# Three-branch gated mixer, layer norms and top-4 mixture of 32 experts

A Trainium2 kernel in Tile, and a series of changes to it. Each change is traced through the code, then its result is given.

The kernel projects 512 tokens of width 1024 through three gated branches, normalises the result, routes each token to 4 of 32 experts, and normalises again. For each expert, TensorE multiplies gathered rows by the weights into PSUM, while ScalarE and VectorE evacuate, activate and scale the results and GpSimd gathers the rows and scatter-adds the outputs into `accd`. Weights stream through a ring of 19 tiles spread over several pools, 12 loads per expert. Rows above 64 of an expert run under runtime `If` blocks, and rows above 192, with the last expert's rows above 64, run in `general`. Tracked tile dependencies order the engines, and the last expert's first 64 rows are added in PSUM on top of the sums read back from `accd`.

## The inputs

The reference program's inputs, by name, type and shape:

~~~text
x: float32 [1, 512, 1024]
w_in: float32 [1, 1024, 9216]
b_in: float32 [1, 9216]
conv_a: float32 [1, 3, 1024]
w_out_a: float32 [1, 1024, 1024]
w_pool: float32 [1, 4, 256, 256]
scale_pool: float32 [1, 1024]
conv_c: float32 [1, 31, 1024]
conv_c_b: float32 [1, 1024]
ln_c_g: float32 [1, 1024]
ln_c_b: float32 [1, 1024]
w_out_c: float32 [1, 1024, 1024]
b_out_c: float32 [1, 1024]
w_o: float32 [1, 1024, 1024]
ln1_g: float32 [1, 1024]
ln1_b: float32 [1, 1024]
w_router: float32 [1, 1024, 32]
b_router: float32 [1, 32]
w_gu: float32 [1, 32, 1024, 2048]
b_gu: float32 [1, 32, 2048]
w_down: float32 [1, 32, 1024, 1024]
b_down: float32 [1, 32, 1024]
ln2_g: float32 [1, 1024]
ln2_b: float32 [1, 1024]
~~~

## The kernel

This version passes the check below. Parts that the changes do not touch are left out, as marked.

~~~python
import math
from collections import deque
from contextlib import ExitStack
import concourse.bass as bass
import concourse.tile as tile
from concourse import mybir
from concourse._compat import with_exitstack
F32 = mybir.dt.float32
F32R = mybir.dt.float32r
BF = mybir.dt.bfloat16
I32 = mybir.dt.int32
U32 = mybir.dt.uint32
AF = mybir.ActivationFunctionType
OP = mybir.AluOpType
AX = mybir.AxisListType
PSUM = bass.MemoryType.PSUM
ENG = mybir.EngineType
D = 1024
T = 512
KT = D // 128
NT = T // 128
E = 32
TOPK = 4
ALPHA = 2.0 ** 0.25
EPS = 1e-5
LIMIT = 7.0
SWA = 1.702
@with_exitstack
def hybrid_kernel(ctx, tc, x, w_in, b_in, conv_a, w_out_a, w_pool, scale_pool, conv_c, conv_c_b,
# ... lines 30 to 35 left out
    def row_bcast(v, n):
        return bass.AP(tensor=v.tensor, offset=v.offset, ap=[[0, 128], [1, n]])
    consts = ctx.enter_context(tc.tile_pool(name="consts", bufs=1))
    wA = ctx.enter_context(tc.tile_pool(name="wA", bufs=4))
    mixB_cm = tc.tile_pool(name="mixB", bufs=1, side="right")
    mixA_cm = tc.tile_pool(name="mixA", bufs=1, side="right")
    split_cm = tc.tile_pool(name="split", bufs=3, side="right")
    ps_cm = tc.tile_pool(name="psm", bufs=1, space=PSUM)
# ... lines 44 to 48 left out
    ident = consts.tile([128, 128], F32, name="ident")
    jp = mixA.tile([128, 128], F32, name="jp")
# ... lines 51 to 53 left out
    warm = mixA.tile([128, 1], F32, name="warm")
# ... lines 55 to 57 left out
    for t in range(NT):
        xt_ = split.tile([128, D], F32, name="xk", tag="wh" if t % 2 else "wl")
        nc.sync.dma_start(xt_, x2[t * 128:(t + 1) * 128, :])
        xk.append(xt_)
    def cols(w, c0, n=256):
        return w.rearrange("(k p) e -> p k e", p=128)[:, :, c0:c0 + n]
    SEC = {n: i * D for i, n in enumerate(("gb", "gc", "h", "p", "ga", "glb", "g0", "g1", "g2"))}
# ... lines 65 to 67 left out
    def want(key, src):
        jobs.append((key, src))
    def win_chunks(names):
        for c in range(0, KT, 2):
            for n in names:
                want((n, c), cols(win, SEC[n] + c * 128))
# ... lines 74 to 89 left out
    def load_next():
        if njob[0] < len(jobs):
            key, src = jobs[njob[0]]
            njob[0] += 1
            if key[0] == "bg":
                t_ = wA.tile([96, 2 * D], F32, name="bgraw", tag="w")
                for q in range(3):
                    nc.sync.dma_start(t_[32 * q:32 * q + 32, :], b_gu[0])
            else:
                t_ = wA.tile([128, 8, 256], F32, name="w", tag="w")
# ... lines 100 to 106 left out
    praw = mixA.tile([128, 4, 128], F32, name="praw")
# ... lines 108 to 126 left out
    wp = psm.tile([128, 4, 128], F32, name="acc", tag="acc", bufs=5)
    for j in range(NWARM):
        nc.tensor.transpose(wp[:, j % 4, :], ident, ident)
    prm = mixA.tile([128, 512], F32, name="prm")
    XHt = mixA.tile([128, KT, T], F32R, name="xh")
    XLt = mixA.tile([128, KT, T], F32R, name="xl")
    XH = [XHt[:, k, :] for k in range(KT)]
    XL = [XLt[:, k, :] for k in range(KT)]
    for t in range(NT):
        ts = slice(t * 128, (t + 1) * 128)
        for kk in range(0, KT, 4):
            p_ = psm.tile([128, 4, 128], F32, name="acc", tag="acc", bufs=5)
# ... lines 139 to 142 left out
    def P(nm, i):
        c = pcol[nm] + i
        return prm[:, c:c + 1]
    def bin_(sec, c):
        return P("b_in", SEC[sec] // 128 + c)
    onesm = mixA.tile([128, 128], F32, name="onesm")
    nc.vector.memset(onesm, 1.0 / D)
    rcnt = mixA.tile([128, 4, 16], F32, name="rcnt")
    tcol = mixA.tile([128, 16], F32, name="tcol")
# ... lines 152 to 156 left out
    identb = consts.tile([128, 128], BF, name="identb")
    nc.vector.tensor_copy(identb, ident)
    identr = consts.tile([128, 128], F32R, name="identr")
    nc.vector.tensor_copy(identr, ident)
    def tmp(name):
        return mixA.tile([128, T], F32, name=name, tag="t", bufs=7)
    def slotb(name, dt=F32):
        return mixB.tile([128, T], dt, name=name, tag="b", bufs=20)
    def slotu(name, dt=F32R):
        return mixA.tile([128, T], dt, name=name, tag="u", bufs=16)
# ... lines 167 to 170 left out
    CC, UAH, UAL, M = {}, {}, {}, {}
    PLH, PLL = {}, {}
    SH, SL = {}, {}
    MH, ML = {}, {}
    st = {}
    def hilo(src, mk, name, eng=None):
        eng = eng or nc.gpsimd
        h_ = mk(name + "h", F32R)
# ... lines 179 to 182 left out
    def post_glb(c, ps):
        s = tmp("sg")
        nc.scalar.activation(s, ps, AF.Sigmoid, bias=bin_("glb", c))
        st["sg", c] = s
    def post_ga(c, ps):
        v = mixA.tile([128, 30 + T], F32, name="v", tag="v", bufs=5)
# ... lines 189 to 198 left out
        def addsum():
            if c == 0:
                st["sum"] = mixA.tile([128, T], F32, name="csum", tag="csum")
# ... lines 202 to 209 left out
                def f():
                    tap0(k)
                    tap(k)
# ... lines 213 to 219 left out
    def ln_tasks():
        def mean():
            pm = psm.tile([128, T], F32, name="stat", tag="stat", bufs=1)
            nc.tensor.matmul(pm, onesm, st["sum"], start=True, stop=True)
            st["pm"] = pm
# ... lines 225 to 227 left out
        def center(c):
            def f():
# ... lines 230 to 232 left out
                if c == 0:
                    st["sq"] = mixA.tile([128, T], F32, name="csq", tag="csum")
# ... lines 235 to 240 left out
        def var():
            pv = psm.tile([128, T], F32, name="stat", tag="stat", bufs=1)
            nc.tensor.matmul(pv, onesm, st["sq"], start=True, stop=True)
            st["pv"] = pv
# ... lines 245 to 247 left out
        def rstd():
            a = tmp("va")
            nc.vector.tensor_scalar(a, st["pv"], EPS, None, op0=OP.add)
            y = mixA.tile([128, T], F32, name="rstd")
# ... lines 252 to 279 left out
    def post_gc(c, ps):
        g = tmp("gc")
        nc.scalar.activation(g, ps, AF.Identity, bias=bin_("gc", c))
        st["gc", c] = g
    def post_h(c, ps):
        u = mixA.tile([128, 2 + T], F32, name="u", tag="ut", bufs=2)
# ... lines 286 to 295 left out
    def post_gb(c, ps):
        a = st.pop(("ca", c))
        nc.vector.scalar_tensor_tensor(a, ps, bin_("gb", c), a, op0=OP.add, op1=OP.mult)
        UAH[c], UAL[c] = hilo(a, slotu, "ua")
    def post_gate(i):
        def f(c, ps):
            s = tmp("sg")
            nc.scalar.activation(s, ps, AF.Sigmoid, bias=bin_(f"g{i}", c))
            st["g", i, c] = s
        return f
    def post_ya(c, ps):
        m = slotb("m")
        nc.vector.tensor_mul(m, ps, st.pop(("g", 0, c)))
        M[c] = m
    def post_p(c, ps):
        g = c // 2
        w = 2 << g
        pt = mixA.tile([128, 16 + T], F32, name="pt", tag="pt", bufs=2)
        nc.gpsimd.memset(pt[:, 0:16], 0.0)
        nc.scalar.activation(pt[:, 16:], ps, AF.Identity, bias=bin_("p", c))
        def f():
            s = pt
            for l in range(g + 1):
                sh = 1 << l
                lo = 2 * sh - 1
                n = mixA.tile([128, 16 + T], F32, name="pw", tag="pw", bufs=2)
# ... lines 322 to 332 left out
    def post_yb(c, ps):
        g = st.pop(("g", 1, c))
        nc.vector.scalar_tensor_tensor(g, ps, P("scale_pool", c), g, op0=OP.mult, op1=OP.mult)
        nc.gpsimd.tensor_add(M[c], M[c], g)
# ... lines 337 to 342 left out
    def wo_split(n, a, pool, tags):
        ch = chunks["wo", n]
        if tags:
            h_, l_ = (pool.tile([128, 4, 256], F32R, name="oh", tag=g) for g in tags)
        else:
            h_, l_ = pool.tile([128, 2, 4, 256], F32R, name="ohl", tag="wb2").rearrange("p a k e -> a p k e")
# ... lines 349 to 371 left out
    def do_split(i):
# ... lines 373 to 387 left out
        h_ = split.tile([128, nk, 128], F32R, name="wh", tag="wh")
        l_ = split.tile([128, nk, 128], F32R, name="wl", tag="wl")
# ... lines 390 to 397 left out
    RHS = {"ya": (UAH, UAL), "yb": (PLH, PLL), "yc": (SH, SL)}
    def do_mm(i):
        kind, c, _ = steps[i]
        h_, l_ = wsp.pop(i)
        ps = psm.tile([128, T], F32, name="acc", tag="acc", bufs=5)
# ... lines 403 to 418 left out
    AHEAD = 2
# ... lines 420 to 422 left out
    for i, (kind, c, post) in enumerate(steps):
# ... lines 424 to 452 left out
        if i == 0:
            pp = psm.tile([128, 512], F32, name="acc", tag="acc", bufs=5)
# ... lines 455 to 478 left out
    rt = ctx.enter_context(tc.tile_pool(name="rt", bufs=1, reuse_waits="tile"))
    wT = ctx.enter_context(tc.tile_pool(name="wT", bufs=4, reuse_waits="tile"))
    wB1, wB2 = (ctx.enter_context(tc.tile_pool(name=n, bufs=4, reuse_waits="tile")) for n in ("wB1", "wB2"))
    tok_cm = tc.tile_pool(name="tok", bufs=1, reuse_waits="tile")
    tok = tok_cm.__enter__()
    psf_cm = tc.tile_pool(name="psf", bufs=1, space=PSUM, reuse_waits="tile")
    psf = psf_cm.__enter__()
    ln = tok
    R01, R23, gb1, misc = [wT.tile([128, 2, D], F32, name="tk", tag="wt") for _ in range(4)]
    zrow = gb1[:, 0, :]
    misc = misc.rearrange("p a d -> p (a d)")
    jp = ln.tile([128, 128], F32, name="jp2")
    onesm = ln.tile([128, 128], F32, name="onesd")
    wr, wc = (misc[:, 256 * i:256 * i + 256].rearrange("p (k e) -> p k e", k=KT) for i in range(2))
    lraw = ln.tile([16, 128], F32, name="lraw")
    R = [(R01, R23)[t // 2][:, t % 2, :] for t in range(NT)]
# ... lines 495 to 497 left out
    brb = ln.tile([128, E], F32, name="brb")
    nc.sync.dma_start(brb, row_bcast(b_router[0], E))
    for t in range(NT):
        nc.sync.dma_start(R[t], x2[t * 128:(t + 1) * 128, :])
    wjobs = []
    for e in range(E):
        for k in range(KT):
            wjobs.append((("gu", e, k), w_gu[0, e, k * 128:(k + 1) * 128, :]))
        for j in range(4):
            wjobs.append((("dn", e, j), w_down[0, e, j * 256:(j + 1) * 256, :].rearrange("(k p) d -> p k d", p=128)))
    W = {}
    wn = [0]
    wpools = [(wB1, "wb1")] * 4 + [(wA, "w")] * 3 + [(wB2, "wb2")] * 2 + [(wA, "w")] + [(wB2, "wb2")] * 2
    RING = 12 + NB3 + 4
    lds, held = [], []
    def wload(n):
        for _ in range(n):
            if wn[0] >= len(wjobs):
                return
            key, src = wjobs[wn[0]]
            pool, tag = wpools[wn[0] % RING]
            shp = [128, 2 * D] if key[0] == "gu" else [128, 2, D]
            t_ = pool.tile(shp, F32, name="w", tag=tag)
            def ld(t_=t_, src=src):
                i = nc.sync.dma_start(t_, src).ins
                if len(lds) >= PACE:
                    tc.add_manual_dep(i, lds[-PACE].name, mybir.DependencyInfo(
                        mybir.DependencyClass.Sync, mybir.DependencyReason.DATA), reason="a few loads under way at a time")
                lds.append(i)
            held.append(ld) if wn[0] >= len(wjobs) - HELD else ld()
            W[key] = t_
            wn[0] += 1
    nc.gpsimd.iota(jp, pattern=[[1, 128]], base=0, channel_multiplier=-1, allow_small_or_imprecise_dtypes=True)
    je = ln.tile([96, E], F32, name="je")
    nc.gpsimd.iota(je, pattern=[[1, E]], base=0, channel_multiplier=-1, allow_small_or_imprecise_dtypes=True)
    pi = ln.tile([128, 5], I32, name="pi")
    nc.gpsimd.iota(pi[:, 0:1], pattern=[[0, 1]], base=0, channel_multiplier=1)
    iote = ln.tile([128, E], F32, name="iote")
    nc.gpsimd.iota(iote, pattern=[[1, E]], base=0, channel_multiplier=0, allow_small_or_imprecise_dtypes=True)
    iots = rt.tile([128, 192], F32, name="iots")
    nc.gpsimd.iota(iots, pattern=[[1, 192]], base=1, channel_multiplier=0, allow_small_or_imprecise_dtypes=True)
# ... lines 539 to 544 left out
    NTOK = T + 128
    x1d = tc.dram_tile([NTOK, D], F32, name="x1d")
    accd = tc.dram_tile([NTOK, D], F32, name="accd")
    repm = rt.tile([64, 2, 128], BF, name="repm")
    before = ln.tile([128, 128], BF, name="before")
    ones = ln.tile([128, 128], BF, name="ones")
    sel = rt.tile([96, E], BF, name="sel")
    bgp = rt.tile([96, 2 * D], BF, name="bgp")
    aux = rt.tile([128, NT, E, 6], BF, name="aux")
    cst = rt.tile([128, 3, 3], F32, name="cst")
    kk = rt.tile([128, 3], F32, name="kk")
    def consts_a():
        nc.vector.tensor_scalar(before, jp, 0.0, None, op0=OP.is_gt)
        nc.vector.memset(ones, 1.0)
        nc.vector.tensor_scalar(repm.rearrange("p u c -> p (u c)"), jr, 0.0, None, op0=OP.is_equal)
        jf = ln.tile([96, 3, E], F32, name="jf")
        for q in range(3):
            nc.vector.tensor_scalar(jf[:, q, :], je, -32.0 * q, None, op0=OP.is_equal)
        nc.vector.tensor_add(jf[:, 0, :], jf[:, 0, :], jf[:, 1, :])
        nc.vector.tensor_add(sel, jf[:, 0, :], jf[:, 2, :])
    def consts_b():
        nc.vector.memset(offx, 0.0)
        nc.vector.memset(offx[:, E - 1:E], 128.0)
        for j, (v, op) in enumerate(((63, OP.bitwise_and), (31, OP.bitwise_and),
                                     (6, OP.logical_shift_right), (5, OP.logical_shift_right))):
            nc.vector.tensor_single_scalar(pi[:, j + 1:j + 2], pi[:, 0:1], v, op=op)
        pf = ln.tile([128, 5], F32, name="pf")
        nc.vector.tensor_copy(pf, pi)
        for u in range(3):
            nc.vector.memset(cst[:, u, 0:2], float(1 << u))
            nc.vector.tensor_scalar(kk[:, u:u + 1], pf[:, u:u + 1], float(T), float(1 << u), op0=OP.add, op1=OP.mult)
        nc.vector.tensor_scalar(cst[:, :, 2], kk, -1.0, None, op0=OP.mult)
        nc.vector.tensor_add(kk[:, 1:3], kk[:, 1:3], pf[:, 3:5])
        for t in range(NT):
            nc.vector.memset(aux[:, t, :, 0], 128.0 * t)
        nc.vector.tensor_copy(aux[:, :, :, 1], pf[:, 0:1, None].to_broadcast([128, NT, E]))
        nc.vector.memset(aux[:, :, :, 2], 1.0)
    def bias_parts(step):
        lo = 32 * step
        if step == 0:
            st["bt"] = split.tile([96, 2 * D], BF, name="bt", tag="wh")
# ... lines 586 to 592 left out
    def wo_mm(n, t, mid=None):
        ts = slice(t * 128, (t + 1) * 128)
        ps = psf.tile([128, 256], F32, name="acc", tag="acc", bufs=3)
        for k in range(KT):
            if k == 4 and mid:
                mid()
            h_, l_ = hs[n, k // 4]
            nc.tensor.matmul(ps, MH[k][:, ts], h_[:, k % 4, :], start=k == 0, stop=False)
            nc.tensor.matmul(ps, ML[k][:, ts], h_[:, k % 4, :], start=False, stop=False)
            nc.tensor.matmul(ps, MH[k][:, ts], l_[:, k % 4, :], start=False, stop=k == KT - 1)
        sl = R[t][:, n * 256:(n + 1) * 256]
        nc.vector.scalar_tensor_tensor(sl, sl, ALPHA, ps, op0=OP.mult, op1=OP.add)
        if n == 0:
            bst[t] = ln.tile([128, 4, 6], F32, name="bst", bufs=4)
        nc.vector.bn_stats(bst[t][:, n, :], sl)
    bst, Q, MK, RT, LP = {}, {}, {}, {}, {}
    nrt = [0]
    posa = rt.tile([128, NT, E], F32, name="posa")
    cnt = rt.tile([1, E], I32, name="cnt")
    cnx = rt.tile([1, E], I32, name="cnx")
    cmx = rt.tile([1, 1], I32, name="cmx")
    offx = rt.tile([128, E], F32, name="offx")
    lnc = ln.tile([128, 16], F32, name="lnc")
    wsum = ln.tile([128, 2, E], F32, name="wsum")
    L0 = ln.tile([128, NT, E], F32, name="l0")
    v8 = ln.tile([128, NT, 8], F32, name="v8")
    oh = misc[:, 512:1024].rearrange("p (t j e) -> p t j e", t=NT, j=TOPK)
    gd = ln.tile([128, NT, E], F32, name="gd")
    def router_prep(step):
        if step == 0:
            lps = psf.tile([128, 16], F32, name="lnp", tag="rtp", bufs=2)
            nc.tensor.transpose(lps, lraw, ident[0:16, 0:16])
            nc.vector.tensor_copy(lnc, lps)
            nc.vector.tensor_tensor(wc, wr, lnc[:, 0:8, None].to_broadcast([128, KT, E]), op=OP.mult)
            nc.vector.tensor_tensor(wr, wr, lnc[:, 8:16, None].to_broadcast([128, KT, E]), op=OP.mult)
            for i, w in enumerate((wc, wr)):
                nc.vector.tensor_reduce(wsum[:, i, :], w.rearrange("p k e -> p e k"), axis=AX.X, op=OP.add)
        else:
            mp = psf.tile([128, 2, E], F32, name="wmean", tag="rtp", bufs=2)
# ... lines 632 to 634 left out
    def rsq_a(mv, pool):
        q = pool.tile([128, 4], F32, name="rsq", bufs=2)
# ... lines 637 to 645 left out
    def ln_a(t):
        mv = ln.tile([128, 2], F32, name="mv", bufs=2)
        nc.vector.bn_aggr(mv, bst.pop(t))
        Q[t] = rsq_a(mv, ln), mv
    def ln_b(t):
        rsq_b(*Q[t])
# ... lines 652 to 665 left out
    def acc_init(t):
        nc.scalar.activation(R[t], R[t], AF.Copy, scale=ALPHA)
        nc.gpsimd.dma_start(accd[t * 128:(t + 1) * 128, :], R[t])
    def tr_r(t, k0, n=4):
        p_ = psf.tile([128, n, 128], F32, name="rtp", tag="rtp", bufs=2)
        for j in range(n):
            nc.tensor.transpose(p_[:, j, :], R[t][:, (k0 + j) * 128:(k0 + j + 1) * 128], ident)
        q = 1024 + 512 * (nrt[0] % 2)
        nrt[0] += 1
        xt_ = misc[:, q:q + 128 * n].rearrange("p (n c) -> p n c", n=n)
        nc.scalar.activation(xt_, p_, AF.Copy)
        RT[t, k0] = xt_
    def lg_mm(t, k0, n=4):
        xt_ = RT.pop((t, k0))
        if k0 in (0, 4):
            LP[t] = psf.tile([128, E], F32, name="lg", tag="lg", bufs=2)
        for j in range(n):
            k = k0 + j
            nc.tensor.matmul(LP[t], xt_[:, j, :], wc[:, k, :], start=k in (0, 4), stop=k in (3, 7))
        if k0 == 0:
            nc.vector.tensor_copy(L0[:, t, :], LP.pop(t))
    def route_a(t):
        rs = Q[t][0][:, 1:2]
        lg = ln.tile([128, E], F32, name="lgs", bufs=2)
        nc.vector.scalar_tensor_tensor(lg, L0[:, t, :], rs, brb, op0=OP.mult, op1=OP.add)
        nc.vector.scalar_tensor_tensor(lg, LP.pop(t), rs, lg, op0=OP.mult, op1=OP.add)
        i8 = ln.tile([128, 8], U32, name="i8", bufs=2)
        nc.vector.max_with_indices(v8[:, t, :], i8, lg)
        fi = ln.tile([128, TOPK], F32, name="fi", bufs=2)
        nc.vector.tensor_copy(fi, i8[:, 0:TOPK])
        nc.vector.tensor_tensor(oh[:, t], iote[:, None, :].to_broadcast([128, TOPK, E]),
                                fi[:, :, None].to_broadcast([128, TOPK, E]), op=OP.is_equal)
        mk = ln.tile([128, E], F32, name="mk", bufs=2)
        nc.vector.tensor_reduce(mk, oh[:, t].rearrange("p j e -> p e j"), axis=AX.X, op=OP.add)
        mb = ln.tile([128, E], BF, name=f"mb{t}")
        nc.vector.tensor_copy(mb, mk)
        MK[t] = mb
    def route_b(t):
        pp_ = psf.tile([128, 2, E], F32, name="pos", tag="pos", bufs=1)
        for q in range(t):
            nc.tensor.matmul(pp_[:, 0, :], ones, MK[q], start=q == 0, stop=False)
        nc.tensor.matmul(pp_[:, 0, :], before, MK[t], start=t == 0, stop=True)
        if t == NT - 1:
            for q in range(NT):
                nc.tensor.matmul(pp_[:, 1, :], ones, MK[q], start=q == 0, stop=q == NT - 1)
        nc.vector.scalar_tensor_tensor(posa[:, t, :], pp_[:, 0, :], 1.0, MK[t], op0=OP.add, op1=OP.mult)
        if t == NT - 1:
            nc.vector.tensor_copy(cnt, pp_[0:1, 1, :])
            nc.vector.tensor_copy(cnx, cnt)
            nc.vector.tensor_scalar(cnx[:, E - 1:E], cnt[:, E - 1:E], 128.0, None, op0=OP.add)
            nc.vector.tensor_reduce(cmx, cnx, axis=AX.X, op=OP.max)
    def gates():
        d = ln.tile([128, NT, TOPK], F32, name="gdif")
        nc.vector.tensor_tensor(d, v8[:, :, 0:TOPK], v8[:, :, 0:1].to_broadcast([128, NT, TOPK]), op=OP.subtract)
        ex = ln.tile([128, NT, TOPK], F32, name="gex")
        nc.scalar.activation(ex, d, AF.Exp)
        nc.scalar.activation(wrm, wrm, AF.Sigmoid)
        sm = ln.tile([128, NT], F32, name="gsum")
        nc.vector.tensor_reduce(sm, ex, axis=AX.X, op=OP.add)
        nc.vector.reciprocal(sm, sm)
        nc.vector.tensor_tensor(ex, ex, sm[:, :, None].to_broadcast([128, NT, TOPK]), op=OP.mult)
        nc.vector.tensor_tensor(oh, oh, ex[:, :, :, None].to_broadcast([128, NT, TOPK, E]), op=OP.mult)
        nc.vector.tensor_reduce(gd, oh.rearrange("p t j e -> p t e j"), axis=AX.X, op=OP.add)
        nc.vector.tensor_copy(aux[:, :, :, 3], gd)
        gr = ln.tile([128, NT, E], F32, name="gr")
        nc.vector.tensor_sub(gr, gd, aux[:, :, :, 3])
        nc.vector.tensor_copy(aux[:, :, :, 4], gr)
        nc.vector.tensor_sub(aux[:, :, :, 5], gr, aux[:, :, :, 4])
    wrm = ln.tile([128, 1], F32, name="wrm")
    def split_wo(n):
        for a in range(2):
            wo_split(n, a, *((split, ("wh", "wl")) if n == 3 else (wB2, None)))
        chunks.pop(("wo", n))
# ... lines 739 to 792 left out
    moe = ctx.enter_context(tc.tile_pool(name="moe", bufs=1, side="right", reuse_waits="tile"))
    wB3 = ctx.enter_context(tc.tile_pool(name="wB3", bufs=NB3, side="right", reuse_waits="tile"))
# ... lines 795 to 805 left out
    XGb = [moe.tile([128, D], F32, name=f"xg{q}") for q in range(2)]
# ... lines 807 to 814 left out
    def prep_s(e):
        S = moe.tile([128, NT, 192], BF, name="S", bufs=2)
        for t in range(NT):
            one_hot(S, 0, 192, posa[:, t, e:e + 1], t)
        SL_[e] = S
    def finish_idx(ix, sums, c, k):
        p, n = sums.shape[0], sums.shape[1:-1]
        m = math.prod(n)
        f = moe.tile([128, m, 3], F32, name=f"ixf{m}", bufs=2)[0:p]
        r = moe.tile([128, m], F32, name=f"ixr{m}", bufs=2)[0:p]
# ... lines 825 to 833 left out
    def gather(dst, rows, ix):
        nc.gpsimd.indirect_dma_start(out=dst, out_offset=None, in_=rows,
                                     in_offset=bass.IndirectOffsetOnAxis(ap=ix, axis=0))
    def scatter(rows, ix, src):
        nc.gpsimd.indirect_dma_start(out=rows, out_offset=bass.IndirectOffsetOnAxis(ap=ix, axis=0),
                                     in_=src, in_offset=None, compute_op=OP.add)
    def pool_count(e):
        return nc.values_load(cnt[0:1, e:e + 1], engines=[ENG.Pool], min_val=0, max_val=T)
    def by_rows(e, f, many=True):
        n = pool_count(e)
        def pick(lo, hi):
# ... lines 845 to 852 left out
    IX, GA = slice(0, 3), slice(3, 6)
    def prep_a(e, cs=slice(0, 6)):
        S = SL_[e]
        ip = pse.tile([64, 3, 6], F32, name="ip", tag="tr")
        for g in range(3):
            for t in range(NT):
                nc.tensor.matmul(ip[:, g, cs], S[:, t, 64 * g:64 * g + 64], aux[:, t, e, cs], start=t == 0, stop=t == NT - 1)
        if e not in EV:
            EV[e] = moe.tile([64, 3, 6], BF, name="ev", bufs=LEAD)
            IXF[e] = moe.tile([64, 1], I32, name="ixw", bufs=LEAD)
            IXH[e] = moe.tile([64, 1], I32, name="ixh", bufs=LEAD + 2)
            IDX[e] = moe.tile([128, 6], I32, name="ix", bufs=LEAD + 2)
            GATE[e] = moe.tile([128, 6], F32, name="ga", bufs=LEAD + 2)
        if cs is not GA:
            finish_idx(IXF[e], ip[:, 0:1, 0:3], cst[0:64, 0:1, :], kk[0:64, 0:1])
        nc.vector.tensor_copy(EV[e][:, :, cs], ip[:, :, cs])
        if cs is not GA:
            by_rows(e, lambda n: gather(XGb[e % 2][0:n, :], x1rows[0], IXF[e][0:n, :]))
    def more_sums(ev, cs, us=(0, 1)):
        G = ev.shape[1]
        ip = pse.tile([128, G, len(us), 6], F32, name="ipr", tag="tr")
        for g in range(G):
            for i, u in enumerate(us):
                nc.tensor.matmul(ip[:, g, i, cs], repm[:, u, :], ev[:, g, cs], start=True, stop=True)
        return ip
    def prep_b(e, cs=slice(0, 6)):
        ip = more_sums(EV[e], cs)
        if cs is not GA:
            finish_idx(IDX[e].rearrange("p (g u) -> p g u", u=2), ip[:, :, :, 0:3],
                       cst[:, None, 1:3, :].to_broadcast([128, 3, 2, 3]), kk[:, None, 1:3].to_broadcast([128, 3, 2]))
            nc.vector.tensor_scalar(IXH[e], IDX[e][0:64, 0:1], 1.0, None, op0=OP.add)
        if cs is not IX:
            nc.vector.tensor_reduce(GATE[e].rearrange("p (g u) -> p g u", u=2), ip[:, :, :, 3:6], axis=AX.X, op=OP.add)
    def hint(label, rv, n=64):
        tc.mark_branch_hint_location(label, hint=(rv > n), engines=[ENG.PE])
    def by_more(rv, f, label=None):
        with tc.If(rv > 64, label=label):
            with tc.If(rv > 96) as c:
                f(1, 1)
            with c.Else():
                f(1, 2)
            with tc.If(rv > 128):
                with tc.If(rv > 160) as c:
                    f(2, 1)
                with c.Else():
                    f(2, 2)
    def prep_6(e):
        XG6[e] = [moe.tile([128, D // 2], F32, name="xg6", bufs=2) for _ in range(2)]
        by_more(pool_count(e), lambda g, u: gather(XG6[e][g - 1][:, 0:D >> u], x1rows[u], IDX[e][:, 2 * g + u - 1:2 * g + u]))
    def transp4(src, n=4):
        p_ = pse.tile([128, n, 128], F32, name="tr", tag="tr")
# ... lines 904 to 906 left out
    def prep_t(e):
        xg = XGb[e % 2]
        p_ = pse.tile([128, KT, 64], F32, name="trx", tag="tr")
        for k in range(KT):
            nc.tensor.transpose(p_[:, k, :], xg[0:64, k * 128:(k + 1) * 128], ident[0:64, 0:64])
        XT[e] = moe.tile([128, KT, 64], F32, name="xt", bufs=2)
        nc.scalar.activation(XT[e], p_, AF.Copy)
    UNITS = [("gu", k, a) for k in range(4) for a in range(2)]
    UNITS += [("gu", k, 0) for k in range(4, 8)] + [("gu", k, 1) for k in range(4, 8)]
    UNITS += [("dn", k, 0) for k in range(KT)]
    NU = len(UNITS)
    LAST = [("gu", k, a) for k in range(KT) for a in range(2)] + UNITS[16:]
    def act_chunk(a, h):
        g = moe.tile([128, 256], F32, name="ag", bufs=2)
        s = moe.tile([128, 256], F32, name="as", bufs=2)
# ... lines 922 to 933 left out
        def part(self, p_, i):
            return p_[self.m * i:self.m * i + self.m, :]
        def gu_bias(self, hp, b):
            for i in range(self.n):
                c = 512 * (self.n * b + i)
                nc.tensor.matmul(self.part(hp, i), self.sel, bgp[:, c:c + 512], start=True, stop=False)
# ... lines 940 to 948 left out
    class More(Group):
        def __init__(self, e, u, ix, ga, x, p, **w):
            super().__init__(e, u, **w)
            self.u, self.ix, self.ga, self.x, self.p = u, ix, ga, x, p
        def transp(self, v):
            return transp4(lambda j: v[:, j * 128:(j + 1) * 128], KT // self.n)
        def blocks(self, v):
            j_ = KT // self.n
            return v[:, 0:128 * j_].rearrange("p (j c) -> p j c", j=j_)
        def gu(self):
            xT = self.blocks(self.x)
            j_ = KT // self.n
            nc.scalar.activation(xT, self.transp(self.x), AF.Copy)
            for b in range(4 // self.n):
                hp = pse.tile([128, 512], F32, name="gu6", tag="tr")
                self.gu_bias(hp, b)
                for k in range(KT):
                    i = k // j_
                    self.gu_mm(hp, b, k, xT[:, k % j_, self.m * i:self.m * i + self.m], False, k == KT - 1)
                act_chunk(self.p[:, 0, 256 * b:256 * b + 256], hp)
        def down(self):
            aT = self.blocks(self.p[:, 1, :])
            nc.scalar.activation(aT, self.transp(self.p[:, 0, :]), AF.Copy)
            dp = pse.tile([128, self.w], F32, name="dp6", tag="tr")
            for k in range(KT):
                self.dn_mm(dp, k, aT)
            y = self.p[:, 0, 0:self.w]
            nc.scalar.activation(y, dp, AF.Copy, scale=self.ga)
            scatter(accrows[self.u], self.ix, y)
    def gu_unit(e, j):
        kind, k, a = (UNITS if e < E - 1 else LAST)[j]
        if k == 0:
            HP[e, a] = pse.tile([128, 512], F32, name="gu", tag="gu", bufs=4)
            MAIN[e].gu_bias(HP[e, a], a)
        MAIN[e].gu_mm(HP[e, a], a, k, XT[e][:, k, :], False, k == KT - 1)
    def act(e, a):
        if a == 0:
            ACT_[e] = moe2.tile([128, 2, 256], F32, name="aa")
        act_chunk(ACT_[e][:, a, :], HP.pop((e, a)))
    def act_t(e, a):
        if a == 0:
            AT[e] = moe2.tile([128, 4, 128], F32, name="at")
        p_ = transp4(lambda j: ACT_[e][:, a, j * 128:(j + 1) * 128], 2)
        nc.scalar.activation(AT[e][:, 2 * a:2 * a + 2, :], p_, AF.Copy)
    def dn_unit(e, j):
        k = UNITS[j][1]
        if k == 0:
            DP[e] = pse.tile([128, 512], F32, name="dn", tag="dn")
        MAIN[e].dn_mm(DP[e], k, AT[e])
    def finish(e):
        y = moe.tile([128, 512], F32, name="y", bufs=2)
        nc.scalar.activation(y, DP.pop(e), AF.Copy, scale=GATE[e][:, 0:1])
        def put(n):
            if n == 64:
                return scatter(accrows[1], IDX[e][:, 0:1], y)
            scatter(accrows[1], IDX[e][0:n, 0:1], y[0:n, :])
            scatter(accrows[1], IXH[e][0:n, :], y[64:64 + n, :])
        by_rows(e, put, e < E - 2)
    ENGS = [ENG.PE, ENG.Activation, ENG.DVE, ENG.Pool]
    psf_cm.__exit__(None, None, None)
    pse = ctx.enter_context(tc.tile_pool(name="pse", bufs=2, space=PSUM, reuse_waits="tile"))
# ... lines 1010 to 1021 left out
    wrm2 = moe.tile([128, 1], F32, name="wrm2")
# ... lines 1023 to 1027 left out
    MAIN, MORE = {}, {}
    def branch_gu(e, rv):
        xg = XG6.pop(e)
        pa = [moe.tile([128, 2, 512], F32, name="pa6", bufs=2) for _ in range(2)]
        for g in (1, 2):
            for u in (1, 2):
                c = 2 * g + u - 1
                MORE[e, g, u] = More(e, u, IDX[e][:, c:c + 1], GATE[e][:, c:c + 1], xg[g - 1], pa[g - 1])
        by_more(rv, lambda g, u: MORE[e, g, u].gu(), f"gu_{e}")
        hint(f"dn_{e}", rv)
        wload(8)
    def branch_dn(e, rv):
        by_more(rv, lambda g, u: MORE.pop((e, g, u)).down(), f"dn_{e}")
    nring = [len(wjobs)]
    def ring(shape, dt, name):
        pool, tag = wpools[nring[0] % RING]
        nring[0] += 1
        return pool.tile(shape, dt, name=name, tag=tag)
    FT, FS, GW, FP, LT = [], [], [], [[None, None] for _ in range(NT)], {}
    def last_loads():
        GW.extend(ring([128, 2 * D], F32, "gw") for _ in range(3))
        FS.extend(ring([128, 2, D], F32R, "fs") for _ in range(4))
        FT.extend(GW[q].rearrange("p (t d) -> p t d", t=2) for q in range(2))
        load_sum(nc.sync)
        for q in range(3):
            nc.sync.dma_start(GW[2][32 * q:32 * q + 32, 0:D], b_down[0])
        for ld in held:
            ld()
    def load_sum(eng):
        for q in range(2):
            eng.dma_start(FT[q], accd[256 * q:256 * q + 256, :].rearrange("(t p) d -> p t d", p=128))
    def last_gates():
        b3 = ring([128, 2 * D], F32R, "b3")
        LT["b3"] = b3[:, 0:D]
        LT["gt"], LT["so"] = (b3[:, D + 512 * i:D + 512 * i + 512].rearrange("p (t c) -> p t c", t=NT) for i in range(2))
        LT["ys"] = ring([128, 2, 512], F32R, "ys")
        gs = moe.tile([128, NT, E], F32, name="gs", tag="ag", bufs=2)
        hi = moe.tile([128, NT, E], F32R, name="gh", tag="as", bufs=2)
        g3 = GW[2][:, D:D + NT * 96].rearrange("p (t c) -> p t c", t=NT)
        nc.vector.tensor_reduce(gs, aux[:, :, :, 3:6], axis=AX.X, op=OP.add)
        nc.vector.tensor_copy(hi, gs)
        nc.vector.tensor_copy(g3[:, :, 0:32], hi.bitcast(F32))
        nc.vector.tensor_sub(g3[:, :, 32:64], gs, hi.bitcast(F32))
        nc.vector.tensor_copy(g3[:, :, 64:96], gs)
        p_ = pse.tile([128, 4, 128], F32, name="gT", tag="tr")
        for t in range(NT):
            nc.tensor.transpose(p_[0:96, t, :], g3[:, t, :], ident)
        nc.scalar.activation(LT["gt"][0:96], p_[0:96], AF.Copy)
        p_ = pse.tile([128, 4, 128], F32, name="sT", tag="tr")
        for t in range(NT):
            for q in range(2):
                nc.tensor.matmul(p_[64 * q:64 * q + 64, t, :], SL_[E - 1][:, t, 0:64], identb, start=True, stop=True)
        nc.scalar.activation(LT["so"], p_, AF.Copy)
    def last_bias():
        raw, b3 = GW[2][:, 0:D], LT["b3"]
        nc.scalar.activation(b3[0:96, :], raw[0:96, :], AF.Copy)
        nc.gpsimd.tensor_sub(b3[64:96, :], raw[64:96, :], b3[64:96, :].bitcast(F32))
    def split_sum(t, h_eng, l_eng):
        f = FT[t // 2][:, t % 2, :]
        h_, l_ = LT["f", t] = [v[:, t % 2, :] for v in FS[t // 2 * 2:t // 2 * 2 + 2]]
        if h_eng is nc.scalar:
            nc.scalar.activation(h_, f, AF.Copy)
        else:
            h_eng.tensor_copy(h_, f)
        l_eng.tensor_sub(l_, f, h_.bitcast(F32))
    def last_sum(t, q, tag, bufs=2):
        if FP[t][q] is None:
            FP[t][q] = pse.tile([128, 512], F32, name="fp", tag=tag, bufs=bufs)
        p_ = FP[t][q]
        d = slice(512 * q, 512 * q + 512)
        nc.tensor.matmul(p_, LT["gt"][0:96, t, :], LT["b3"][0:96, d], start=True, stop=False)
        for v in LT["f", t]:
            nc.tensor.matmul(p_, identr, v[:, d], start=False, stop=False)
    def split_sums():
        for t in range(NT):
            split_sum(t, nc.scalar, nc.gpsimd if t == LSP else nc.vector)
    def sums(t, again=False):
        for q in range(2):
            if again:
                nc.tensor.matmul(FP[t][q], LT["gt"][0:96, t, :], LT["b3"][0:96, 0:512], start=False, stop=True)
            last_sum(t, q, *(("gu", 4) if t < 2 else ("tr", 2)))
    def last_y(t):
        for y in LT["y"]:
            for q in range(2):
                p = slice(64 * q, 64 * q + 64)
                nc.tensor.matmul(FP[t][q], LT["so"][p, t, :], y[p, :], start=False, stop=y is LT["y"][1])
    def general():
        with tc.For_i(0, E, 1) as ei:
            pc = moe.tile([128, NT], F32, name="pc")
            nc.vector.tensor_tensor(pc, posa[:, :, bass.ds(ei, 1)].rearrange("p t o -> p (t o)"),
                                    offx[:, bass.ds(ei, 1)].to_broadcast([128, NT]), op=OP.add)
            ax = moe.tile([128, NT, 6], BF, name="ax")
            nc.vector.tensor_copy(ax, aux[:, :, bass.ds(ei, 1), :].rearrange("p t o c -> p t (o c)"))
            sc = moe.tile([96, 64], BF, name="sc")
            nc.vector.tensor_copy(sc, sel[:, bass.ds(ei, 1)].to_broadcast([96, 64]))
            cn = moe.tile([1, 1], I32, name="cn")
            nc.vector.tensor_copy(cn, cnx[:, bass.ds(ei, 1)])
            rv = nc.values_load(cn[0:1, 0:1], min_val=0, max_val=T + 128)
            with tc.If(rv > 192):
                dw = [GW[k // 2][:, k % 2 * D:k % 2 * D + D] for k in range(KT)]
                pa = GW[KT][:, 0:D].rearrange("p (a c) -> p a c", a=2)
                xg = GW[KT][:, D:D + 512]
                def rest(u):
                    with tc.If(rv > 64 * u):
                        S = moe.tile([128, NT, 64], BF, name="Sx")
                        for t in range(NT):
                            one_hot(S, 128, 64, pc[:, t:t + 1], t, 64.0 * (u - 2))
                        ip = pse.tile([64, 6], F32, name="ipx", tag="tr")
                        for t in range(NT):
                            nc.tensor.matmul(ip, S[:, t, :], ax[:, t, :], start=t == 0, stop=t == NT - 1)
                        ev = moe.tile([64, 1, 6], BF, name="evx", bufs=2)
                        nc.vector.tensor_copy(ev[:, 0, :], ip)
                        ip = more_sums(ev, slice(0, 6), (0,))
                        ix = moe.tile([128, 1], I32, name="ixx", bufs=2)
                        finish_idx(ix, ip[:, :, 0, 0:3], cst[:, 1:2, :], kk[:, 1:2])
                        ga = moe.tile([128, 1], F32, name="gax", bufs=2)
                        nc.vector.tensor_reduce(ga, ip[:, :, 0, 3:6], axis=AX.X, op=OP.add)
                        gather(xg, x1rows[1], ix[:, 0:1])
                        m = More(None, 1, ix[:, 0:1], ga[:, 0:1], xg, pa, gw=lambda k: GW[k], dw=lambda k: dw[k], bias=sc)
                        for k in range(KT):
                            nc.scalar.dma_start(GW[k], w_gu[0, bass.ds(ei, 1), k * 128:(k + 1) * 128, :]
                                              .rearrange("o p d -> p (o d)"))
                        m.gu()
                        for k in range(KT):
                            nc.scalar.dma_start(dw[k], w_down[0, bass.ds(ei, 1), k * 128:(k + 1) * 128, :]
                                              .rearrange("o p d -> p (o d)"))
                        m.down()
                        if u + 1 < T // 64 + 2:
                            rest(u + 1)
                rest(3)
    g2b, b2b = XGb
    def load_ln2():
        nc.gpsimd.dma_start(g2b, row_bcast(ln2_g[0], D))
        nc.gpsimd.dma_start(b2b, row_bcast(ln2_b[0], D))
    prev = None
    for e in range(E):
        rv = nc.values_load(cnt[0:1, e:e + 1], engines=ENGS, min_val=0, max_val=T)
        MAIN[e] = Group(e, 1)
        last = e == E - 1
        for j in range(NU):
            (gu_unit if j < 16 else dn_unit)(e, j)
            if j == 0 and e:
                finish(e - 1)
            if j == (0 if last else BC):
                if e:
                    branch_dn(*prev)
                    if last:
                        last_loads()
                    else:
                        wload(4)
                if last:
                    hint("rest", cmax, 192)
                else:
                    hint(f"gu_{e}", rv)
            if e == 0:
                if j == 0:
# ... lines 1184 to 1186 left out
                    moe2 = ctx.enter_context(tc.tile_pool(name="moe2", bufs=1, reuse_waits="tile"))
# ... lines 1188 to 1194 left out
                if j == 4:
                    prep_s(2)
            if j == (14 if last else 11):
                act(e, 0)
            if j == 15:
                if last:
                    GW.extend(ring([128, 2 * D], F32, "gw") for _ in range(KT + 1 - len(GW)))
                    act_t(e, 0)
                    act(e, 1)
                else:
                    act(e, 1)
                    branch_gu(e, rv)
                    act_t(e, 0)
                    if e + 1 < E - 1:
                        prep_6(e + 1)
# ... lines 1210 to 1212 left out
                    if e + 3 < E:
                        prep_s(e + 3)
            if j == TQ and not last:
                act_t(e, 1)
            if j == PB and e + 2 < E:
                prep_b(e + 2)
            if last:
                if j == 8:
                    last_gates()
                if j == BJ:
                    last_bias()
                    split_sums()
                if j == SJ:
                    sums(0)
                if j == 17:
                    act_t(e, 1)
                    with tc.If(cmax > 192, label="rest"):
                        general()
                        load_sum(nc.scalar)
                        split_sums()
                        sums(0, again=True)
                    nc.scalar.activation(wrm2, wrm2, AF.Sqrt)
                    sums(1)
                if j == 19:
                    sums(2)
                if j == 21:
                    last_sum(3, 0, "dn", 2)
        prev = e, rv
        if e == E - 2:
            load_ln2()
            cmax = nc.values_load(cmx[0:1, 0:1], min_val=0, max_val=T + 128)
    e = E - 1
    yh, yl = LT["ys"][:, 0, :], LT["ys"][:, 1, :]
    ga = GATE[e][:, 0:1]
    nc.scalar.activation(yh, DP[e], AF.Copy, scale=ga)
    nc.vector.scalar_tensor_tensor(yl, DP[e], ga, yh.bitcast(F32), op0=OP.mult, op1=OP.subtract)
    LT["y"] = yh, yl
    for t in range(NT):
        if t == NT - 1:
            last_sum(t, 1, "dn", 2)
        last_y(t)
    F = [FT[t // 2][:, t % 2, :] for t in range(NT)]
    bs = rt.tile([128, NT, 2, 6], F32, name="bs2")
    mv = rt.tile([128, NT, 2], F32, name="mv2")
    qs = rt.tile([128, 5, NT], F32, name="rsq2")
    def stats2(t):
        for q in range(2):
            nc.vector.bn_stats(bs[:, t, q, :], FP[t][q])
        nc.vector.bn_aggr(mv[:, t, :], bs[:, t])
    def rsq2_a(g):
        nc.vector.tensor_scalar(qs[:, 0, g], mv[:, g, 1], EPS, None, op0=OP.add)
        nc.scalar.activation(qs[:, 1, g], qs[:, 0, g], AF.Sqrt)
# ... lines 1265 to 1284 left out
    def store(t, d):
        nc.sync.dma_start(out2[t * 128:(t + 1) * 128, d], F[t][:, d])
# ... lines 1287 to 1307 left out
PSPL = 384
PS2 = (512, 448, 384, 320)
NB3 = 3
LEAD = 3
PACE = 3
HELD = 6
SJ = 15
BJ = 11
BC = 3
TQ = 18
PB = 19
LSP = 3
STEP = 8
NRM = 4.0
POOLK = (("ga", 0), ("yb", 0), ("p", 1))
NWARM = 14
_INS = ["x", "w_in", "b_in", "conv_a", "w_out_a", "w_pool", "scale_pool", "conv_c", "conv_c_b", "ln_c_g", "ln_c_b",
        "w_out_c", "b_out_c", "w_o", "ln1_g", "ln1_b", "w_router", "b_router", "w_gu", "b_gu", "w_down", "b_down",
        "ln2_g", "ln2_b"]
def kernel(**inputs):
# ... lines 1328 to 1332 left out
    for name in _INS:
        a = _np.ascontiguousarray(inputs[name])
        arrays[f"in_{name}_dram"] = a
        args.append(nc.dram_tensor(f"in_{name}_dram", a.shape, mybir.dt.from_np(a.dtype),
                                   kind="ExternalInput").ap())
    args.append(nc.dram_tensor("out_0_dram", (1, T, D), F32, kind="ExternalOutput").ap())
# ... lines 1339 to 1343 left out
~~~

## The check

Each version is built for the chip and then run in the instruction-level simulator with its race detector on. The run must end, and the outputs must be finite and agree with the reference within bounds. A version can fail by a data race (a PSUM bank conflict among them), a semaphore race, a deadlock, NaN or inf, wrong values, a read of memory that it has not written, or a refusal by the build. The simulator fills memory that was never written with NaN and refuses most reads of bytes that still belong to an earlier tile. Tile gives a tile its slot at its first write; tiles of one tag take their slots in the order in which the code first writes them, while other ready work may be reordered; a deadlock over slots is found when the kernel is built.

## Change 1, to the kernel above

~~~diff
--- before.py
+++ after.py
@@ -509,7 +509,7 @@
     wn = [0]
     wpools = [(wB1, "wb1")] * 4 + [(wA, "w")] * 3 + [(wB2, "wb2")] * 2 + [(wA, "w")] + [(wB2, "wb2")] * 2
     RING = 12 + NB3 + 4
-    lds, held = [], []
+    lds = []
     def wload(n):
         for _ in range(n):
             if wn[0] >= len(wjobs):
@@ -524,7 +524,7 @@
                     tc.add_manual_dep(i, lds[-PACE].name, mybir.DependencyInfo(
                         mybir.DependencyClass.Sync, mybir.DependencyReason.DATA), reason="a few loads under way at a time")
                 lds.append(i)
-            held.append(ld) if wn[0] >= len(wjobs) - HELD else ld()
+            ld()
             W[key] = t_
             wn[0] += 1
     nc.gpsimd.iota(jp, pattern=[[1, 128]], base=0, channel_multiplier=-1, allow_small_or_imprecise_dtypes=True)
@@ -605,7 +605,7 @@
         if n == 0:
             bst[t] = ln.tile([128, 4, 6], F32, name="bst", bufs=4)
         nc.vector.bn_stats(bst[t][:, n, :], sl)
-    bst, Q, MK, RT, LP = {}, {}, {}, {}, {}
+    bst, Q, MK, RT, LP = {}, {}, {}, {}, []
     nrt = [0]
     posa = rt.tile([128, NT, E], F32, name="posa")
     cnt = rt.tile([1, E], I32, name="cnt")
@@ -614,7 +614,6 @@
     offx = rt.tile([128, E], F32, name="offx")
     lnc = ln.tile([128, 16], F32, name="lnc")
     wsum = ln.tile([128, 2, E], F32, name="wsum")
-    L0 = ln.tile([128, NT, E], F32, name="l0")
     v8 = ln.tile([128, NT, 8], F32, name="v8")
     oh = misc[:, 512:1024].rearrange("p (t j e) -> p t j e", t=NT, j=TOPK)
     gd = ln.tile([128, NT, E], F32, name="gd")
@@ -677,28 +676,22 @@
         RT[t, k0] = xt_
     def lg_mm(t, k0, n=4):
         xt_ = RT.pop((t, k0))
-        if k0 in (0, 4):
-            LP[t] = psf.tile([128, E], F32, name="lg", tag="lg", bufs=2)
+        if not LP:
+            LP.append(psf.tile([128, NT, 2, E], F32, name="lg", tag="lg", bufs=1))
         for j in range(n):
             k = k0 + j
-            nc.tensor.matmul(LP[t], xt_[:, j, :], wc[:, k, :], start=k in (0, 4), stop=k in (3, 7))
-        if k0 == 0:
-            nc.vector.tensor_copy(L0[:, t, :], LP.pop(t))
+            nc.tensor.matmul(LP[0][:, t, k // 4, :], xt_[:, j, :], wc[:, k, :], start=k in (0, 4), stop=k in (3, 7))
     def route_a(t):
         rs = Q[t][0][:, 1:2]
         lg = ln.tile([128, E], F32, name="lgs", bufs=2)
-        nc.vector.scalar_tensor_tensor(lg, L0[:, t, :], rs, brb, op0=OP.mult, op1=OP.add)
-        nc.vector.scalar_tensor_tensor(lg, LP.pop(t), rs, lg, op0=OP.mult, op1=OP.add)
+        nc.vector.scalar_tensor_tensor(lg, LP[0][:, t, 0, :], rs, brb, op0=OP.mult, op1=OP.add)
+        nc.vector.scalar_tensor_tensor(lg, LP[0][:, t, 1, :], rs, lg, op0=OP.mult, op1=OP.add)
         i8 = ln.tile([128, 8], U32, name="i8", bufs=2)
         nc.vector.max_with_indices(v8[:, t, :], i8, lg)
-        fi = ln.tile([128, TOPK], F32, name="fi", bufs=2)
-        nc.vector.tensor_copy(fi, i8[:, 0:TOPK])
         nc.vector.tensor_tensor(oh[:, t], iote[:, None, :].to_broadcast([128, TOPK, E]),
-                                fi[:, :, None].to_broadcast([128, TOPK, E]), op=OP.is_equal)
-        mk = ln.tile([128, E], F32, name="mk", bufs=2)
-        nc.vector.tensor_reduce(mk, oh[:, t].rearrange("p j e -> p e j"), axis=AX.X, op=OP.add)
+                                i8[:, 0:TOPK, None].to_broadcast([128, TOPK, E]), op=OP.is_equal)
         mb = ln.tile([128, E], BF, name=f"mb{t}")
-        nc.vector.tensor_copy(mb, mk)
+        nc.vector.tensor_reduce(mb, oh[:, t].rearrange("p j e -> p e j"), axis=AX.X, op=OP.max)
         MK[t] = mb
     def route_b(t):
         pp_ = psf.tile([128, 2, E], F32, name="pos", tag="pos", bufs=1)
@@ -1048,11 +1041,9 @@
         GW.extend(ring([128, 2 * D], F32, "gw") for _ in range(3))
         FS.extend(ring([128, 2, D], F32R, "fs") for _ in range(4))
         FT.extend(GW[q].rearrange("p (t d) -> p t d", t=2) for q in range(2))
-        load_sum(nc.sync)
         for q in range(3):
-            nc.sync.dma_start(GW[2][32 * q:32 * q + 32, 0:D], b_down[0])
-        for ld in held:
-            ld()
+            nc.gpsimd.dma_start(GW[2][32 * q:32 * q + 32, 0:D], b_down[0])
+        load_sum(nc.gpsimd)
     def load_sum(eng):
         for q in range(2):
             eng.dma_start(FT[q], accd[256 * q:256 * q + 256, :].rearrange("(t p) d -> p t d", p=128))
@@ -1202,9 +1193,9 @@
                     act_t(e, 0)
                     act(e, 1)
                 else:
-                    act(e, 1)
                     branch_gu(e, rv)
                     act_t(e, 0)
+                    act(e, 1)
                     if e + 1 < E - 1:
                         prep_6(e + 1)
                     prep_t(e + 1)
@@ -1219,21 +1210,19 @@
             if last:
                 if j == 8:
                     last_gates()
-                if j == BJ:
-                    last_bias()
-                    split_sums()
-                if j == SJ:
-                    sums(0)
                 if j == 17:
                     act_t(e, 1)
+                    last_bias()
                     with tc.If(cmax > 192, label="rest"):
                         general()
                         load_sum(nc.scalar)
-                        split_sums()
-                        sums(0, again=True)
+                    split_sums()
                     nc.scalar.activation(wrm2, wrm2, AF.Sqrt)
+                if j == 18:
+                    sums(0)
+                if j == 19:
                     sums(1)
-                if j == 19:
+                if j == 20:
                     sums(2)
                 if j == 21:
                     last_sum(3, 0, "dn", 2)
@@ -1310,9 +1299,6 @@
 NB3 = 3
 LEAD = 3
 PACE = 3
-HELD = 6
-SJ = 15
-BJ = 11
 BC = 3
 TQ = 18
 PB = 19
~~~

The change gathers all router logits in one `LP` tile, issues every weight load immediately, puts `last_loads` on `nc.gpsimd`, moves `branch_gu` before `act(e, 1)`, and runs `last_bias`, `split_sums` and `sums` later. Two things are to be checked: whether each accumulation group in `LP[0]` finishes before another `start` in its bank, and whether `split_sums` reads final `accd` sums and `last_bias` reads `GW[2]` before `general` overwrites it.

`LP[0]` holds 4 × 2 × 32 fp32 values, 1,024 bytes per partition, so its eight groups share one 2 KiB bank. A call of `lg_mm` at its `n=4` issues `k0` to `k0 + 3`: the first matmul starts (`k` is 0 or 4) and the fourth stops (`k` is 3 or 7). The Trainium skill's PSUM page states that a start clears the bank's written bits, not its data, and that matmuls complete in program order. Tracked dependencies keep the accesses to one bank in code order, so each group is closed before the next start, and finished sums stay readable for `route_a`.

At e = 31, j = 0, `finish(e - 1)` and `branch_dn(*prev)` issue their scatters before `last_loads` reads `accd`, and the dependency on `accd` orders them. At j = 17 `last_bias()` copies `GW[2]` into `b3`, a separate ring tile, ahead of the `If`, so the write of `GW[2]` in `general` waits for that read. When the branch is taken, `load_sum(nc.scalar)` refills `FT` after `general`. The single `split_sums()` follows the `If`, and `sums(0)` to `sums(2)` follow at j = 18 to 20, so both paths use final contents.

Verdict: it passes the check.

Result: the version passed the check.

## Change 2, on top of change 1

~~~diff
--- before.py
+++ after.py
@@ -509,7 +509,7 @@
     wn = [0]
     wpools = [(wB1, "wb1")] * 4 + [(wA, "w")] * 3 + [(wB2, "wb2")] * 2 + [(wA, "w")] + [(wB2, "wb2")] * 2
     RING = 12 + NB3 + 4
-    lds = []
+    lds, held = [], []
     def wload(n):
         for _ in range(n):
             if wn[0] >= len(wjobs):
@@ -524,7 +524,7 @@
                     tc.add_manual_dep(i, lds[-PACE].name, mybir.DependencyInfo(
                         mybir.DependencyClass.Sync, mybir.DependencyReason.DATA), reason="a few loads under way at a time")
                 lds.append(i)
-            ld()
+            held.append(ld) if wn[0] >= len(wjobs) - HELD else ld()
             W[key] = t_
             wn[0] += 1
     nc.gpsimd.iota(jp, pattern=[[1, 128]], base=0, channel_multiplier=-1, allow_small_or_imprecise_dtypes=True)
@@ -1041,9 +1041,11 @@
         GW.extend(ring([128, 2 * D], F32, "gw") for _ in range(3))
         FS.extend(ring([128, 2, D], F32R, "fs") for _ in range(4))
         FT.extend(GW[q].rearrange("p (t d) -> p t d", t=2) for q in range(2))
+        load_sum(nc.sync)
         for q in range(3):
-            nc.gpsimd.dma_start(GW[2][32 * q:32 * q + 32, 0:D], b_down[0])
-        load_sum(nc.gpsimd)
+            nc.sync.dma_start(GW[2][32 * q:32 * q + 32, 0:D], b_down[0])
+        for ld in held:
+            ld()
     def load_sum(eng):
         for q in range(2):
             eng.dma_start(FT[q], accd[256 * q:256 * q + 256, :].rearrange("(t p) d -> p t d", p=128))
@@ -1210,19 +1212,21 @@
             if last:
                 if j == 8:
                     last_gates()
+                if j == BJ:
+                    last_bias()
+                    split_sums()
+                if j == SJ:
+                    sums(0)
                 if j == 17:
                     act_t(e, 1)
-                    last_bias()
                     with tc.If(cmax > 192, label="rest"):
                         general()
                         load_sum(nc.scalar)
-                    split_sums()
+                        split_sums()
+                        sums(0, again=True)
                     nc.scalar.activation(wrm2, wrm2, AF.Sqrt)
-                if j == 18:
-                    sums(0)
+                    sums(1)
                 if j == 19:
-                    sums(1)
-                if j == 20:
                     sums(2)
                 if j == 21:
                     last_sum(3, 0, "dn", 2)
@@ -1299,6 +1303,9 @@
 NB3 = 3
 LEAD = 3
 PACE = 3
+HELD = 6
+SJ = 15
+BJ = 11
 BC = 3
 TQ = 18
 PB = 19
~~~

The change defers the final `HELD` weight loads to `last_loads`, returns its loads to `nc.sync`, and runs `last_bias`, `split_sums` and `sums(0)` early, repeating the latter two under `cmax > 192`. Two things are to be checked: whether the `held` tiles get their slots and data before `gu_unit` and `dn_unit` read them, and whether `sums(0, again=True)` rebuilds `FP[0]` from the reloaded `FT` alone.

There are 384 jobs, 12 per expert, and `HELD = 6` defers jobs 378 to 383: gate-up chunks 6 and 7 and the four down chunks of expert 31. `last_loads` issues them at e = 31, j = 0. `LAST` first reads chunk 6 at j = 12, and `dn_unit` begins at j = 16, so each load precedes its reads. With `RING` at 19, their ring positions last held jobs 359 to 364, of experts 29 and 30, whose final readers end at e = 30, j = 15. `load_sum(nc.sync)`, issued first, needs the scatters up to expert 30's and the slots of `GW`, which expert 30's weights leave; none of these needs a held tile.

`sums(0)` at j = 15 opens `FP[0][q]`, a full bank of 512 fp32 columns, and leaves it open. Under the `If`, `load_sum(nc.scalar)` refills `FT` and `split_sums()` rewrites the splits. The `again` matmul closes the group with `stop=True`; `last_sum` then starts over the same 512 columns and 128 partitions, overwriting the old sum and the extra product. `gt` and `b3` are untouched by `general`. `last_y` closes the group on either path.

Verdict: it passes the check.

Result: the version passed the check.

## Change 3, to the kernel above

~~~diff
--- before.py
+++ after.py
@@ -563,8 +563,6 @@
         nc.vector.tensor_add(jf[:, 0, :], jf[:, 0, :], jf[:, 1, :])
         nc.vector.tensor_add(sel, jf[:, 0, :], jf[:, 2, :])
     def consts_b():
-        nc.vector.memset(offx, 0.0)
-        nc.vector.memset(offx[:, E - 1:E], 128.0)
         for j, (v, op) in enumerate(((63, OP.bitwise_and), (31, OP.bitwise_and),
                                      (6, OP.logical_shift_right), (5, OP.logical_shift_right))):
             nc.vector.tensor_single_scalar(pi[:, j + 1:j + 2], pi[:, 0:1], v, op=op)
@@ -609,9 +607,7 @@
     nrt = [0]
     posa = rt.tile([128, NT, E], F32, name="posa")
     cnt = rt.tile([1, E], I32, name="cnt")
-    cnx = rt.tile([1, E], I32, name="cnx")
-    cmx = rt.tile([1, 1], I32, name="cmx")
-    offx = rt.tile([128, E], F32, name="offx")
+    cmx = rt.tile([1, 2], I32, name="cmx")
     lnc = ln.tile([128, 16], F32, name="lnc")
     wsum = ln.tile([128, 2, E], F32, name="wsum")
     L0 = ln.tile([128, NT, E], F32, name="l0")
@@ -711,9 +707,9 @@
         nc.vector.scalar_tensor_tensor(posa[:, t, :], pp_[:, 0, :], 1.0, MK[t], op0=OP.add, op1=OP.mult)
         if t == NT - 1:
             nc.vector.tensor_copy(cnt, pp_[0:1, 1, :])
-            nc.vector.tensor_copy(cnx, cnt)
-            nc.vector.tensor_scalar(cnx[:, E - 1:E], cnt[:, E - 1:E], 128.0, None, op0=OP.add)
-            nc.vector.tensor_reduce(cmx, cnx, axis=AX.X, op=OP.max)
+            nc.vector.tensor_reduce(cmx[:, 0:1], cnt, axis=AX.X, op=OP.max)
+            nc.vector.tensor_scalar(cmx[:, 1:2], cmx[:, 0:1], -128.0, None, op0=OP.add)
+            nc.vector.tensor_tensor(cmx[:, 1:2], cmx[:, 1:2], cnt[:, E - 1:E], op=OP.max)
     def gates():
         d = ln.tile([128, NT, TOPK], F32, name="gdif")
         nc.vector.tensor_tensor(d, v8[:, :, 0:TOPK], v8[:, :, 0:1].to_broadcast([128, NT, TOPK]), op=OP.subtract)
@@ -883,8 +879,8 @@
             nc.vector.tensor_scalar(IXH[e], IDX[e][0:64, 0:1], 1.0, None, op0=OP.add)
         if cs is not IX:
             nc.vector.tensor_reduce(GATE[e].rearrange("p (g u) -> p g u", u=2), ip[:, :, :, 3:6], axis=AX.X, op=OP.add)
-    def hint(label, rv, n=64):
-        tc.mark_branch_hint_location(label, hint=(rv > n), engines=[ENG.PE])
+    def hint(label, rv):
+        tc.mark_branch_hint_location(label, hint=(rv > 64), engines=[ENG.PE])
     def by_more(rv, f, label=None):
         with tc.If(rv > 64, label=label):
             with tc.If(rv > 96) as c:
@@ -1034,10 +1030,13 @@
                 c = 2 * g + u - 1
                 MORE[e, g, u] = More(e, u, IDX[e][:, c:c + 1], GATE[e][:, c:c + 1], xg[g - 1], pa[g - 1])
         by_more(rv, lambda g, u: MORE[e, g, u].gu(), f"gu_{e}")
-        hint(f"dn_{e}", rv)
+        if e < E - 1:
+            hint(f"dn_{e}", rv)
+        else:
+            hint("rest", mx)
         wload(8)
     def branch_dn(e, rv):
-        by_more(rv, lambda g, u: MORE.pop((e, g, u)).down(), f"dn_{e}")
+        by_more(rv, lambda g, u: MORE.pop((e, g, u)).down(), f"dn_{e}" if e < E - 1 else None)
     nring = [len(wjobs)]
     def ring(shape, dt, name):
         pool, tag = wpools[nring[0] % RING]
@@ -1114,15 +1113,14 @@
     def general():
         with tc.For_i(0, E, 1) as ei:
             pc = moe.tile([128, NT], F32, name="pc")
-            nc.vector.tensor_tensor(pc, posa[:, :, bass.ds(ei, 1)].rearrange("p t o -> p (t o)"),
-                                    offx[:, bass.ds(ei, 1)].to_broadcast([128, NT]), op=OP.add)
+            nc.vector.tensor_copy(pc, posa[:, :, bass.ds(ei, 1)].rearrange("p t o -> p (t o)"))
             ax = moe.tile([128, NT, 6], BF, name="ax")
             nc.vector.tensor_copy(ax, aux[:, :, bass.ds(ei, 1), :].rearrange("p t o c -> p t (o c)"))
             sc = moe.tile([96, 64], BF, name="sc")
             nc.vector.tensor_copy(sc, sel[:, bass.ds(ei, 1)].to_broadcast([96, 64]))
             cn = moe.tile([1, 1], I32, name="cn")
-            nc.vector.tensor_copy(cn, cnx[:, bass.ds(ei, 1)])
-            rv = nc.values_load(cn[0:1, 0:1], min_val=0, max_val=T + 128)
+            nc.vector.tensor_copy(cn, cnt[:, bass.ds(ei, 1)])
+            rv = nc.values_load(cn[0:1, 0:1], min_val=0, max_val=T)
             with tc.If(rv > 192):
                 dw = [GW[k // 2][:, k % 2 * D:k % 2 * D + D] for k in range(KT)]
                 pa = GW[KT][:, 0:D].rearrange("p (a c) -> p a c", a=2)
@@ -1152,7 +1150,7 @@
                             nc.scalar.dma_start(dw[k], w_down[0, bass.ds(ei, 1), k * 128:(k + 1) * 128, :]
                                               .rearrange("o p d -> p (o d)"))
                         m.down()
-                        if u + 1 < T // 64 + 2:
+                        if u + 1 < T // 64:
                             rest(u + 1)
                 rest(3)
     g2b, b2b = XGb
@@ -1168,17 +1166,14 @@
             (gu_unit if j < 16 else dn_unit)(e, j)
             if j == 0 and e:
                 finish(e - 1)
-            if j == (0 if last else BC):
+            if j == BC:
                 if e:
                     branch_dn(*prev)
                     if last:
                         last_loads()
                     else:
                         wload(4)
-                if last:
-                    hint("rest", cmax, 192)
-                else:
-                    hint(f"gu_{e}", rv)
+                hint(f"gu_{e}", rv)
             if e == 0:
                 if j == 0:
                     gates()
@@ -1199,14 +1194,14 @@
             if j == 15:
                 if last:
                     GW.extend(ring([128, 2 * D], F32, "gw") for _ in range(KT + 1 - len(GW)))
+                    branch_gu(e, rv)
                     act_t(e, 0)
                     act(e, 1)
                 else:
                     act(e, 1)
                     branch_gu(e, rv)
                     act_t(e, 0)
-                    if e + 1 < E - 1:
-                        prep_6(e + 1)
+                    prep_6(e + 1)
                     prep_t(e + 1)
                     if e + 2 < E:
                         prep_a(e + 2)
@@ -1226,8 +1221,10 @@
                     sums(0)
                 if j == 17:
                     act_t(e, 1)
-                    with tc.If(cmax > 192, label="rest"):
-                        general()
+                    with tc.If(mx > 64, label="rest"):
+                        branch_dn(e, rv)
+                        with tc.If(cmax > 192):
+                            general()
                         load_sum(nc.scalar)
                         split_sums()
                         sums(0, again=True)
@@ -1240,7 +1237,7 @@
         prev = e, rv
         if e == E - 2:
             load_ln2()
-            cmax = nc.values_load(cmx[0:1, 0:1], min_val=0, max_val=T + 128)
+            cmax, mx = (nc.values_load(cmx[0:1, i:i + 1], min_val=0, max_val=T) for i in range(2))
     e = E - 1
     yh, yl = LT["ys"][:, 0, :], LT["ys"][:, 1, :]
     ga = GATE[e][:, 0:1]
~~~

The change drops `offx` and `cnx`, sends the last expert's rows 65 to 192 through `branch_gu` and `branch_dn`, and guards the tail with a new value `mx`. Two things are to be checked: whether `mx > 64` holds exactly when `cnt[E-1]` exceeds 64 or some count exceeds 192, and whether `b3` and `ys` can take their `ring` slots given `branch_gu`'s reads of the last expert's weights.

`cmx[:, 1:2]` becomes the larger of `max(cnt) - 128` and `cnt[E-1]`. It exceeds 64 exactly when some count exceeds 192 or the last count exceeds 64, so the guard is right.

`nring` starts at 384, and 384 % 19 = 4. Tag `wb2` has four slots; their last weight tiles are jobs 368, 369 and 371, down chunks of expert 30, and job 372, gate-up chunk 0 of expert 31. `branch_dn(*prev)` at j = 3 ends the use of the first three. `b3` takes one at j = 8, when `last_gates` writes `gt`. At j = 11 `split_sums` writes `FS[0]` and `FS[1]` into the other two.

For t = 2, `l_eng.tensor_sub` first writes `FS[3]` and needs the fourth slot. Job 372 keeps it until `branch_gu(e, rv)` at j = 15 has read it. Those reads sit in an `If`, scheduled as one unit behind the code at j = 11. The subtraction waits for the release, the release for the branch, and the branch for the subtraction. `ys`, first written after the loop, is never reached.

Verdict: it deadlocks.

Result: the version deadlocked.

~~~text
DeadlockException: Deadlock detected!
Tile fs_25473 (needed by I-25536, InstTensorTensor from kernel.py::1091) is waiting for a slot of tag 'wb2' of pool 'wB2' (bufs=4); all of that tag's slots are held by b3_25498, fs_25470, fs_25471, w_24534.
If the tiles on a line above must be live at the same time, raise bufs= for their tag or give some of them another tag.
  line 1336, in kernel: with tile.TileContext(nc) as tc:
~~~
